# A change to a kernel

A Trainium2 kernel in raw Bass. Each change is traced through the code before it is run; then its result is given, and at the end why.

## The inputs

From the reference program:

~~~python
D_MODEL = 1024
BATCH = 1
SEQ = 512
DEPTH = 2
N_MIXERS = 2
EPS = 1e-6
SSM_EXPAND = 2
SSM_D_INNER = SSM_EXPAND * D_MODEL
SSM_HEAD_DIM = 64
SSM_HEADS = SSM_D_INNER // SSM_HEAD_DIM
SSM_GROUPS = 8
SSM_HEADS_PER_GROUP = SSM_HEADS // SSM_GROUPS
SSM_STATE = 128
SSM_CONV = 4
SSM_CHUNK = 128
SSM_BC_DIM = SSM_GROUPS * SSM_STATE
SSM_CONV_DIM = SSM_D_INNER + 2 * SSM_BC_DIM
SSM_IN_DIM = SSM_D_INNER + SSM_CONV_DIM + SSM_HEADS
ATT_HEAD_DIM = 64
ATT_Q_HEADS = D_MODEL // ATT_HEAD_DIM
ATT_KV_HEADS = 4
ATT_GQA = ATT_Q_HEADS // ATT_KV_HEADS
ATT_WIDTH = ATT_Q_HEADS * ATT_HEAD_DIM
ATT_KV_WIDTH = ATT_KV_HEADS * ATT_HEAD_DIM
ATT_IN_DIM = 2 * ATT_WIDTH + 2 * ATT_KV_WIDTH
WINDOW = 128
ATT_BLOCK = 128
ROPE_THETA = 500000.0
ROPE_DIM = ATT_HEAD_DIM // 4
N_SSM_LAYERS = (DEPTH + 1) // 2
N_ATT_LAYERS = DEPTH // 2
DEPTH_2 = 1
GDN_HEADS = 4
GDN_HEAD_DIM = 128
MLSTM_HEADS = 4
MLSTM_HEAD_DIM = 128
GDN_W = GDN_HEADS * GDN_HEAD_DIM
CONV_WIDTH = 4
GDN_CHUNK = 64
def setup_inputs(seed=0):
    out = dict(first_inputs(seed))
    for name, value in second_inputs(seed + 1).items():
        if name != "x":
            out[name + "_2"] = value
    return out
def setup_inputs(seed=0):
    import zlib
    import numpy as np
    out = dict(_drawn_inputs(seed))
    spreads = {}
    factors = {'att_sinks': 7.412,
     'norm_mix_w_2': 8.0,
     'gdn_norm_w_2': 22.122,
     'mlstm_i_bias_2': 41.374,
     'mlstm_norm_w_2': 64.0,
     'norm_xa_w_2': 22.646,
     'norm_mem_w_2': 22.414,
     'norm_ffn_w_2': 64.0,
     'peer_u_2': 2.676,
     'norm_final_w_2': 32.342}
    for name, (base, spread) in spreads.items():
        noise = np.random.default_rng([zlib.crc32(name.encode()), seed]).standard_normal(out[name].shape)
        drawn = base * np.exp(spread * noise) if base else spread * noise
        out[name] = __import__('jax').numpy.asarray(drawn.astype(out[name].dtype))
    for name, factor in factors.items():
        out[name] = (out[name] * factor).astype(out[name].dtype)
    return out
~~~

## The kernel

This version passes the check below. Parts that the changes do not touch are left out, as marked.

~~~python
from contextlib import ExitStack
import concourse.bass as bass
from concourse import mybir
F32 = mybir.dt.float32
F32R = mybir.dt.float32r
U32 = mybir.dt.uint32
I32 = mybir.dt.int32
ALU = mybir.AluOpType
ACT = mybir.ActivationFunctionType
AX = mybir.AxisListType
P = 128
SEQ = 512
TT = SEQ // P
D = 1024
# ... lines 15 to 20 left out
HEADS, HD = 32, 64
GROUPS, STATE = 8, 128
HPG = HEADS // GROUPS
CONV = 4
XS_T, BC_T = DI // P, GROUPS * STATE // P
CM_T = XS_T + 2 * BC_T
QH, KVH, AD = 16, 4, 64
QW, KVW = QH * AD, KVH * AD
HEAD_ORDER = [8 * a + 4 * b + i for a in range(2) for i in range(4) for b in range(2)]
# ... lines 30 to 32 left out
GH, GD = 4, 128
MH, MD = 4, 128
MEM = 256
XH, XD = 4, 256
# ... lines 37 to 53 left out
        _, per, base = self.turn
        assert self.n == per
        self.turn, self.n = None, base + count * per
class Machine:
# ... lines 58 to 63 left out
        self.banks = [ctx.enter_context(nc.psum_tensor(f"bank{i}", [P, 512], F32)) for i in range(8)]
# ... lines 65 to 73 left out
        self.dve_step = ctx.enter_context(nc.semaphore("dve_step"))
        self.act_step = ctx.enter_context(nc.semaphore("act_step"))
        self.pool_step = ctx.enter_context(nc.semaphore("pool_step"))
        sb = lambda n, s, d=F32: ctx.enter_context(nc.sbuf_tensor(n, s, d))
        self.ident = sb("ident", [P, P])
        self.ones = sb("ones", [P, P])
        self.zero = sb("zero", [P, 1])
        self.upto = sb("upto", [P, P])
        self.after = sb("after", [P, P])
# ... lines 83 to 85 left out
        self.floor = nc.sbuf_base
# ... lines 87 to 95 left out
    def open_parts(self, scope):
        self.parts = scope.enter_context(self.nc.sbuf_tensor(f"w_parts_{self.unit}", [P, 2, 2, UNIT], F32R))
    def at(self, kb, name, shape, dtype=F32):
        return self.nc.alloc_sbuf_tensor_at(name, shape, dtype, offset=self.floor + int(kb * 1024))
    def place_parts(self):
        self.parts = self.at(PARTS_AT, f"w_parts_{self.unit}", [P, 2, 2, UNIT], F32R)
    def steps(self, eng, sem):
        return Steps(eng, sem, self.steps_at.get(id(sem), 0))
    def keep(self, steps):
        self.steps_at[id(steps.sem)] = steps.n
# ... lines 106 to 111 left out
        at = self.ins["col_at"][name] + i
# ... lines 113 to 153 left out
        high, low = ((m.parts if parts is None else parts)[:, u % 2, x, :] for x in range(2))
# ... lines 155 to 210 left out
class NormTurn:
    def __init__(self, m, c, name, src, turned, gain, tiles, width, banks, kb, kb_diag):
        self.m, self.src, self.turned = m, src, turned
        self.gain, self.tiles, self.width, self.banks = gain, tiles, width, banks
# ... lines 215 to 218 left out
        self.sums_ready, self.mean_ready, self.rstd_ready, self.diag_ready = sem("sums"), sem("mean"), sem("rstd"), sem("diag")
# ... lines 220 to 249 left out
    def scalar_turned(self, act):
        for k in range(self.width // P):
            act.wait_ge(self.turned_in_bank, k + 1)
            act.activation(self.turned[0][:, k, :], self.banks[k % len(self.banks)][:, 0:self.tiles * P], ACT.Copy,
                           scale=self.gain(k)).then_inc(self.high_ready, 1)
# ... lines 255 to 262 left out
        self.sums = m.at(kb, name + "_sums", [P, pieces, TT])
# ... lines 264 to 307 left out
        mm = pe.transpose(self.bank(k)[:, t * P:(t + 1) * P], self.src[:, t, k * P:(k + 1) * P], self.m.ident[:, :])
# ... lines 309 to 328 left out
class PlainOut(Out):
# ... lines 330 to 334 left out
    def tensor(self, pe, before_bank=nothing, beside=nothing):
        def after(ch, kk):
# ... lines 337 to 349 left out
    def vector(self, dve, step):
        for ch in range(2):
            for t in range(TT):
                self.wait(dve, ch, t)
                here = self.m.resid[:, t, ch * 512:(ch + 1) * 512]
# ... lines 355 to 373 left out
class NormedOut(Out):
# ... lines 375 to 378 left out
        self.sums = m.at(kb + 4, name + "_sums", [P, 2, TT])
# ... lines 380 to 393 left out
    def vector(self, dve, step):
        st, y = self.stat, self.y
        dve.wait_ge(self.gain_loaded, 16)
        for ch in range(2):
            for t in range(TT):
                here = slice(ch * 512, (ch + 1) * 512)
                dve.wait_ge(self.squared, TT * ch + t + 1)
                last = dve.tensor_tensor(y[:, t, here], self.bank_of(ch, t)[:, :], self.gain_row[:, here], ALU.mult)
# ... lines 402 to 415 left out
    def scalar(self, act):
        for ch in range(2):
            for t in range(TT):
                self.wait(act, ch, t)
                act.activation(self.junk[:, t, ch * 512:(ch + 1) * 512], self.bank_of(ch, t)[:, :], ACT.Square,
                               accum_out=self.sums[:, ch, t:t + 1]).then_inc(self.squared, 1)
# ... lines 422 to 428 left out
def load_tokens(m, sp, n):
    here = slice(n * D // 4, (n + 1) * D // 4)
    sp.dma_start(m.resid[:, :, here], m.ins["x"].rearrange("(t p) d -> p t d", p=P)[:, :, here]).then_inc(m.x_loaded[n], 16)
def set_up(m):
    nc = m.nc
    with ExitStack() as c:
        const = m.sem(c, "const")
        block = c.enter_context(nc.Block())
        @block.sync
        def _(sp):
            load_tokens(m, sp, 0)
            sp.dma_start(m.cols[:, :], m.ins["cols"]).then_inc(m.cols_loaded, 16)
        @block.gpsimd
        def _(pool):
            pool.memset(m.zero[:, :], 0.0)
            pool.memset(m.ident[:, :], 0.0).then_inc(const, 1)
            pool.memset(m.ones[:, :], 1.0).then_inc(const, 1)
            pool.wait_ge(const, 2)
            pool.affine_select(out=m.ident[:, :], in_=m.ident[:, :], compare_op=ALU.not_equal, fill=1.0, base=0,
                               pattern=[[-1, P]], channel_multiplier=1)
            pool.affine_select(out=m.upto[:, :], in_=m.ones[:, :], compare_op=ALU.is_ge, fill=0.0, base=0,
                               pattern=[[1, P]], channel_multiplier=-1)
            pool.affine_select(out=m.after[:, :], in_=m.ones[:, :], compare_op=ALU.is_gt, fill=0.0, base=0,
                               pattern=[[-1, P]], channel_multiplier=1)
def mamba(m, mem_h):
    nc = m.nc
    with ExitStack() as c:
        sb = lambda n, s, d=F32: c.enter_context(nc.sbuf_tensor(n, s, d))
        dt_raw = sb("ssm_dt_raw", [P, TT, HEADS])
# ... lines 458 to 467 stand in the diff
def convolve(m, dve, step, tiles, u1, taps, bias, row, acc, silu_done, conv_done):
    tap_at = m.ins["col_at"][taps]
    dve.sem_inc(conv_done, 4)
    with dve.Fori(0, tiles // 4) as i:
        step.loop(i, 16)
        for b in range(4):
            tap = lambda n: m.cols[:, bass.ds(i * 16 + (tap_at + 4 * b + n), 1)]
            bank, half = m.banks[b][:, :], acc[:, b % 2, :]
# ... lines 476 to 489 left out
def silu_convolved(act, tiles, conved, acc, silu_done, conv_done):
    act.sem_inc(silu_done, 2)
    with act.Fori(0, tiles // 2) as i:
        for b in range(2):
            act.wait_ge(conv_done, i * 2 + (4 + b + 1))
            act.activation(conved[:, i * 2 + b, :], acc[:, b, :], ACT.Silu).then_inc(silu_done, 1)
def split_small(pool, w, parts, loaded, split):
# ... lines 497 to 499 left out
    pool.tensor_tensor(parts[:, 1, :, :], w[:, :, :], parts[:, 0, :, :], ALU.subtract).then_inc(split, 1)
class SmallOut:
    def __init__(self, m, c, name, width, banks, kb):
        self.m, self.width, self.banks = m, width, banks
# ... lines 504 to 508 left out
    def tensor(self, pe, h):
        wide, turned = self.banks
# ... lines 511 to 521 left out
    def scalar(self, act, dst, rms):
        act.wait_ge(self.done, 1)
        act.activation(self.narrow[0:self.width, :], self.banks[0][0:self.width, :], ACT.Copy).then_inc(self.copied, 1)
# ... lines 525 to 527 left out
def mamba_in(m, z_gate, conved, dt_raw, rows):
    nc, ins = m.nc, m.ins
    ZC = DI // 512
    with ExitStack() as c:
# ... lines 532 to 544 left out
        block = c.enter_context(nc.Block())
        @block.sync
        def _(sp):
            load_tokens(m, sp, 1)
            sp.dma_start(m.ring[:, 0, :], ins["weights"][0]).then_inc(m.w_loaded[0], 16)
            for n in (2, 3):
                load_tokens(m, sp, n)
            stream_weights(m, sp, RING)
            sp.dma_start(raw.w[:, :, :], ins["ssm_w_dt"]).then_inc(raw.loaded, 16)
            for n, name in enumerate(("ssm_dt_bias", "ssm_a_log", "ssm_d")):
                sp.dma_start(rows[:, n, :], m.row(name, HEADS)).then_inc(rows_loaded, 16)
            stream_weights(m, sp, 4 * ZC + CM_T)
            sp.wait_ge(rows_loaded, 48)
        @block.gpsimd
        def _(pool):
            split_weights(m, pool, 4 * ZC + CM_T)
            split_small(pool, raw.w, raw.parts, raw.loaded, raw.split)
# ... lines 562 to 581 left out
        def _(dve):
            step = m.steps(dve, m.dve_step)
            for k in range(DT):
                turn.vector(dve, k)
            rms.vector(dve, step)
            row.vector_diag(dve)
            row.vector(dve, step)
            convolve(m, dve, step, CM_T, u1, "ssm_conv_w", "ssm_conv_b", row.row[:, :], acc, silu_done, conv_done)
            m.keep(step)
        @block.scalar
        def _(act):
            act.wait_ge(m.cols_loaded, 16)
            for k in range(DT):
                turn.scalar(act, k)
            for t in range(TT):
                rms.scalar_piece(act, t, 0, junk[:, t, :])
            rms.scalar(act)
            for ch in range(ZC):
                for t in range(TT):
                    wait_tokens(m, act, u0, DT, TT, z_done, ch, t)
                    act.activation(z_gate[:, t, ch * 512:(ch + 1) * 512], m.banks[4 * (ch % 2) + t][:, :],
# ... lines 603 to 609 stand in the diff
        sb = lambda n, s, d=F32: c.enter_context(nc.sbuf_tensor(n, s, d))
        b_tok = sb("ssm_b_tok", [P, TT, GROUPS * STATE])
        dt = sb("ssm_dt", [P, TT, HEADS])
        dt_end = sb("ssm_dt_end", [P, TT, HEADS])
# ... lines 614 to 619 stand in the diff
        with ExitStack() as cb:
            sem1 = lambda n: m.sem(cb, n)
            turned, by_act, by_dve = sem1("ssm_turned"), sem1("ssm_by_act"), sem1("ssm_by_dve")
            dve_dt, act_dt, pe_dt = sem1("ssm_dve_dt"), sem1("ssm_act_dt"), sem1("ssm_pe_dt")
# ... lines 624 to 635 stand in the diff
            flat = lambda ap: ap[:, :, :].rearrange("p t h -> p (t h)")
            @block.tensor
            def _(pe):
                for j in range(N_TURN):
                    before = j - len(turn_banks)
                    if before >= 0:
                        pe.wait_ge(by_dve if dve_takes(before) else by_act, taken(before))
                    for t in range(TT):
                        mm = pe.transpose(bank_of(j)[:, t * P:(t + 1) * P], conved[:, j, t * P:(t + 1) * P], m.ident[:, :])
                    mm.then_inc(turned, 1)
                    if j == SUMS_AFTER:
# ... lines 647 to 652 stand in the diff
                def copies(first, last):
                    for j in range(first, last):
                        if dve_takes(j):
# ... lines 656 to 670 stand in the diff
                m.keep(step)
            @block.scalar
            def _(act):
                step = m.steps(act, m.act_step)
                def copies(first, last):
                    for j in range(first, last):
                        if not dve_takes(j):
                            act.wait_ge(turned, j + 1)
                            act.activation(place(j), bank_of(j)[:, :].rearrange("p (t n) -> p t n", t=TT), ACT.Copy)\
                               .then_inc(by_act, 1)
                act.wait_ge(dve_dt, 1)
                u = tmp[:, 0, :]
                step(act.activation(u, flat(dt), ACT.Abs))
                step(act.activation(u, u, ACT.Exp, scale=-1.0))
# ... lines 685 to 730 stand in the diff
                def fade_state(i):
                    ch, g = units[i]
                    if ch > 0:
                        pool.wait_ge(y_done, i + 1)
                        here = heads(state[:, g, :])
                        pool.tensor_tensor(here, here, per_head(group(whole[:, ch, :], g), HPG), ALU.mult).then_inc(faded, 1)
                for i in range(LEAD):
                    prepare(i)
# ... lines 739 to 831 stand in the diff
    with ExitStack() as c:
        turned = [m.at(33 + 32 * x, f"ssm_y_{y}", [P, XS_T, SEQ], F32R) for x, y in enumerate(("high", "low"))]
        squares = m.at(H_AT, "ssm_gate_squares", [P, TT, DI])
        h = [m.at(H_AT + 16 * x, f"att_h_{y}", [P, DT, SEQ], F32R) for x, y in enumerate(("high", "low"))]
        m.place_parts()
        kt = XS_T
        sums, extra = m.at(97, "ssm_gate_sums", [P, TT]), m.at(97.0625, "ssm_gate_extra", [P, TT])
        summed = m.sem(c, "ssm_gate_summed")
        gturn = Turn(m, c, "ssm_gturn", z_gate, turned, lambda k: m.col("ssm_gate_norm", k), lambda k: m.banks[LOWER + k % 4])
        rms = RootMean(m, c, "att_norm", 97.25, 1)
        out = NormedOut(m, c, "ssm_o", kt, turned, gturn.ready, h, lambda k: m.col("pre_norm1", k), rms, z_gate[:, :, 0:D],
# ... lines 843 to 847 left out
        block = c.enter_context(nc.Block())
        @block.sync
        def _(sp):
            out.sync(sp)
            stream_weights(m, sp, kt)
            project.sync(sp)
        @block.gpsimd
        def _(pool):
            split_weights(m, pool, kt)
            split_ahead(m, pool, RING, pause=(out.added, TT))
            split_weights(m, pool, project.units - RING)
        @block.tensor
        def _(pe):
            for k in range(kt):
                if k >= 4:
                    pe.wait_ge(gturn.ready, k - 3)
                for t in range(TT):
                    gturn.tensor(pe, k, t)
            out.tensor(pe)
            project.tensor(pe, norm_m)
# ... lines 868 to 881 left out
        def _(act):
            for k in range(kt):
                gturn.scalar(act, k)
            for t in range(TT):
                act.activation(squares[:, t, :], z_gate[:, t, :], ACT.Square, accum_out=sums[:, t:t + 1]).then_inc(summed, 1)
# ... lines 887 to 895 left out
class PlainTurn:
    def __init__(self, m, c, name, src, turned, tiles, width, banks, gain=None):
        self.gain = gain
        self.m, self.src, self.turned, self.tiles, self.width, self.banks = m, src, turned, tiles, width, banks
# ... lines 900 to 916 left out
    def scalar_turned(self, act):
        for k in range(self.width // P):
            act.wait_ge(self.turned_in_bank, k + 1)
            act.activation(self.turned[0][:, k, :], self.banks[k % len(self.banks)][:, 0:self.tiles * P], ACT.Copy,
                           scale=self.gain(k) if self.gain else 1.0)\
               .then_inc(self.high_ready, 1)
    def vector_turned(self, dve):
        for k in range(self.width // P):
            dve.wait_ge(self.high_ready, k + 1)
            bank = self.banks[k % len(self.banks)][:, 0:self.tiles * P]
            if self.gain:
                dve.scalar_tensor_tensor(self.turned[1][:, k, :], bank, self.gain(k), self.turned[0][:, k, :],
                                         ALU.mult, ALU.subtract).then_inc(self.turned_ready, 1)
# ... lines 930 to 932 left out
def attention(m, qk, v, gate, mem_h):
    nc = m.nc
    turned = m.at(73, "att_turned", [P, (QW + KVW) // P, SEQ])
    attention_core(m, qk, v, gate, turned, mem_h)
    m.clear_signals()
class AttentionIn:
# ... lines 939 to 942 left out
        self.units = self.CH * DT // 2
# ... lines 944 to 970 left out
        for ch in range(self.CH):
# ... lines 972 to 984 left out
    def vector(self, dve, step):
# ... lines 986 to 1001 left out
        for part in (c1, c2, c3):
# ... lines 1003 to 1010 left out
        for t in range(TT):
            heads = qk[:, t, :].rearrange("p (h d) -> p h d", d=AD)
# ... lines 1013 to 1021 left out
def attention_core(m, qk, v, gate, turned, mem_h):
# ... lines 1023 to 1025 left out
    with ExitStack() as c:
# ... lines 1027 to 1040 left out
        units = [(n, jj) for n in range(TT) for jj in range(4)]
        N = len(units)
# ... lines 1043 to 1053 left out
        block = c.enter_context(nc.Block())
        @block.sync
        def _(sp):
            sp.dma_start(sinks[:, :], m.row("att_sinks", QH)).then_inc(sink_loaded, 16)
            stream_weights(m, sp, N)
            sp.wait_ge(side_copied, copies_before(max(turn_after)) + 2)
            sp.dma_start(m.kept[0], mem_v[:, :, :].rearrange("p t d -> p (t d)")).then_inc(side_stored, 16)
            sp.wait_ge(side_copied, N + len(turn_after))
            sp.dma_start(m.kept[1], mem_k[:, :, :].rearrange("p k n -> p (k n)")).then_inc(side_stored, 16)
            sp.wait_ge(side_stored, 32)
        @block.gpsimd
        def _(pool):
            pool.memset(mask[:, :], 0.0).then_inc(mask_made, 1)
            pool.wait_ge(mask_made, 1)
            pool.affine_select(out=mask[:, 0:P], in_=mask[:, 0:P], compare_op=ALU.is_gt, fill=1e30, base=0,
                               pattern=[[1, P]], channel_multiplier=-1)
            pool.affine_select(out=mask[:, P:], in_=mask[:, P:], compare_op=ALU.is_ge, fill=1e30, base=0,
                               pattern=[[-1, P]], channel_multiplier=1).then_inc(mask_made, 1)
            split_weights(m, pool, N)
        @block.tensor
        def _(pe):
            def scores(u):
# ... lines 1076 to 1079 left out
                for x in range(2):
                    j = 2 * jj + x
                    for b in range(2):
                        part = slice(64 * b, 64 * b + 64)
# ... lines 1084 to 1225 left out
HC_T = 3 * GH + 2 * MH
# ... lines 1227 to 1230 left out
        sb = lambda n, s, d=F32: c.enter_context(nc.sbuf_tensor(n, s, d))
        conved = sb("hyb_conved", [P, HC_T, SEQ])
# ... lines 1233 to 1235 left out
        rows = m.at(121, "hyb_rows", [P, 4, GH])
# ... lines 1237 to 1268 left out
        block = c.enter_context(nc.Block())
        @block.sync
        def _(sp):
            out.sync(sp)
            sp.dma_start(raw.w[:, :, :], ins["hyb_w_small"]).then_inc(raw.loaded, 16)
            for n, name in enumerate(("gdn_dt_bias", "gdn_a_log", "mls_i_bias", "mls_f_bias")):
                sp.dma_start(rows[:, n, :], m.row(name, GH)).then_inc(rows_loaded, 16)
            stream_weights(m, sp, kt + CH * DT // 2 + HC_T)
        @block.gpsimd
        def _(pool):
            split_weights(m, pool, kt)
            split_ahead(m, pool, RING, pause=(out.added, TT))
            split_small(pool, raw.w, raw.parts, raw.loaded, raw.split)
            split_weights(m, pool, CH * DT // 2 + HC_T - RING)
# ... lines 1283 to 1297 left out
        def _(dve):
            step = m.steps(dve, m.dve_step)
            turn.vector_turned(dve)
            out.vector(dve, step)
            row.vector_diag(dve)
            dve.memset(v_one[:, :, :, MD:MD + 1], 1.0)
            row.vector(dve, step)
            convolve(m, dve, step, HC_T, u1, "hyb_conv_w", None, row.row[:, :], acc, silu_done, conv_done)
            dve.wait_ge(rows_loaded, 64)
            m.keep(step)
# ... lines 1308 to 1324 left out
def spread(ap, n):
    return ap.rearrange("p (k o) -> p k o", o=1).broadcast_to([ap.shape[0], ap.shape[1], n])
def again(ap, n):
    return ap.rearrange("p (o k) -> p o k", o=1).broadcast_to([ap.shape[0], n, ap.shape[1]])
def delta_net(m, c, conved, mixed, small, gates, rows, norm):
    nc = m.nc
    sb = lambda n, s, d=F32: c.enter_context(nc.sbuf_tensor(n, s, d))
# ... lines 1332 to 1337 left out
    grow = sb("gdn_grow", [P, TT * GH])
    whole = sb("gdn_whole", [P, TT * GH])
    to_end = sb("gdn_to_end", [P, TT * GH])
    tmp = sb("gdn_tmp", [P, 4, TT * GH])
    sums = sb("gdn_sums", [P, 2, TT * GH])
# ... lines 1343 to 1375 left out
    with ExitStack() as cb:
        sem = lambda n: m.sem(cb, n)
        biased, logged, la_ready, cut_ready, cum_done, cum_read = (
            sem("gdn_biased"), sem("gdn_logged"), sem("gdn_la_ready"), sem("gdn_cut_ready"), sem("gdn_cum_done"),
            sem("gdn_cum_read"))
# ... lines 1381 to 1383 left out
        kk_done, seg_done, exp_ready, w2_ready, w2_turned, far_ready, x1_ready, x1_turned, x2_copied, x2_minus = (
            sem("gdn_kk_done"), sem("gdn_seg_done"), sem("gdn_exp_ready"), sem("gdn_w2_ready"), sem("gdn_w2_turned"),
            sem("gdn_far_ready"), sem("gdn_x1_ready"), sem("gdn_x1_turned"), sem("gdn_x2_copied"), sem("gdn_x2_minus"))
# ... lines 1387 to 1396 left out
        block = cb.enter_context(nc.Block())
# ... lines 1398 to 1504 left out
        def _(dve):
# ... lines 1506 to 1553 left out
            for stage, (_lhs, _rhs, outs) in enumerate(inversion):
                for ch in range(TT):
                    bank = result(stage, ch)
                    for kind, X in outs:
                        if kind == "copy":
                            last = dve.tensor_copy(X[:, ch, :], bank)
                        else:
                            last = dve.scalar_tensor_tensor(per4(X[:, ch, :]), per4(bank), 1.0 if kind == "plus" else -1.0,
# ... lines 1562 to 1620 left out
    state = sb("gdn_state", [P, GH * GD])
# ... lines 1622 to 1624 left out
        w_done, old_done, new_ready, sum_done, new_done, state_ready, out_read = (
            sem("gdn_w_done"), sem("gdn_old_done"), sem("gdn_new_ready"), sem("gdn_state_sum_done"), sem("gdn_new_done"),
            sem("gdn_state_ready"), sem("gdn_out_read"))
        gates.place(W3, far_part)
        block = cb.enter_context(nc.Block())
# ... lines 1630 to 1632 left out
        def _(act):
            for t in range(TT - 1):
                act.wait_ge(out_read, t + 1)
                norm.scalar_squares(act, t, 0)
            gates.scalar_weights(act, m.banks[3])
            act.wait_ge(out_read, TT)
            norm.scalar_squares(act, TT - 1, 0)
# ... lines 1640 to 1695 left out
        self.m, self.small, self.rows = m, small, rows
        sb = lambda n, s: c.enter_context(m.nc.sbuf_tensor(n, s, F32))
        self.W = TT * MH
        self.tmp = sb("mls_tmp", [P, 4, self.W])
# ... lines 1700 to 1702 left out
        self.last = sb("mls_last", [MH, TT])
# ... lines 1704 to 1724 left out
        step(act.activation(u, u, ACT.Exp, scale=-1.0))
    def scalar_log(self, act):
        u = self.tmp[:, 1, :]
        act.activation(u, u, ACT.Ln, bias=1.0).then_inc(self.act_p, 1)
# ... lines 1729 to 1751 left out
        part, at_start, last = self.part, self.at_start, self.last
# ... lines 1753 to 1786 left out
        sb = lambda n, s: c.enter_context(m.nc.sbuf_tensor("hyb_hnorm_" + n, s, F32))
        self.sums, self.stat = sb("sums", [P, 2, TT, GH]), sb("stat", [P, 3, 2, TT, GH])
# ... lines 1789 to 1817 left out
        heads = slice(GH * which, GH * which + GH)
# ... lines 1819 to 1831 left out
        _, here, gate, _ = self.part(t, 0)
        flat = here.rearrange("p h d -> p (h d)")
# ... lines 1834 to 1836 left out
        src, here, gate, _ = self.part(t, 1)
# ... lines 1838 to 1843 left out
        src, here, gate, rstd = self.part(TT - 1, 1)
# ... lines 1845 to 1852 left out
    sb = lambda n, s, d=F32: c.enter_context(nc.sbuf_tensor(n, s, d))
# ... lines 1854 to 1857 left out
    state = sb("mls_state", [P, 2, MH, MD + 1])
# ... lines 1859 to 1864 left out
        kv_done, intra_done, inter_done, inter_read, out_read, state_ready = (
            sem("mls_kv_done"), sem("mls_intra_done"), sem("mls_inter_done"), sem("mls_inter_read"), sem("mls_out_read"),
            sem("mls_state_ready"))
        turned, k_ready = sem("mls_turned"), sem("mls_k_ready")
# ... lines 1869 to 1872 left out
        block = cb.enter_context(nc.Block())
# ... lines 1874 to 1955 left out
        def _(pool):
            step = m.steps(pool, m.pool_step)
            for ch in range(TT):
                pool.wait_ge(fade_ready, ch + 1)
                pool.tensor_tensor(fade[:, ch, :, :], fade[:, ch, :, :], again(m.upto[:, :], MH), ALU.mult).then_inc(low_ready, 1)
            for t in range(TT):
                norm.gpsimd_gate(pool, t)
            for t in range(TT - 1):
                norm.gpsimd(pool, step, t, t + 2)
            m.keep(step)
# ... lines 1966 to 2023 left out
        turned = [m.at(90 + 16 * x, f"hyb_turned_{y}", [P, DT, SEQ], F32R) for x, y in enumerate(("high", "low"))]
# ... lines 2025 to 2032 left out
        block = c.enter_context(nc.Block())
        @block.sync
        def _(sp):
            sp.dma_start(v_tok[:, :, :].rearrange("p t d -> p (t d)"), m.kept[0]).then_inc(kept_loaded, 16)
            sp.dma_start(k_ch[:, :, :].rearrange("p k n -> p (k n)"), m.kept[1]).then_inc(kept_loaded, 16)
            stream_weights(m, sp, 2 * DT)
            sp.wait_ge(kept_loaded, 32)
        @block.gpsimd
        def _(pool):
            split_weights(m, pool, 2 * DT)
        @block.tensor
        def _(pe):
            turn.tensor(pe)
            out.tensor(pe)
            for k in range(DT):
                pe.wait_ge(m.w_split, m.unit + 1)
                if k >= 4:
                    pe.wait_ge(q_copied, k - 3)
                column(m, pe, m.unit % RING, h, m.banks[LOWER + k % 4][:, :], out.turn.ready if k == 0 else None)\
                    .then_inc(m.w_used, 1)
                m.unit += 1
        @block.vector
        def _(dve):
            step = m.steps(dve, m.dve_step)
            turn.vector_turned(dve)
            out.vector(dve, step)
            m.keep(step)
        @block.scalar
        def _(act):
            turn.scalar_turned(act)
            out.scalar(act)
            for k in range(DT):
                act.wait_ge(m.w_used, u_q + k + 1)
                act.activation(q_ch[:, k, :], m.banks[LOWER + k % 4][:, :], ACT.Copy).then_inc(q_copied, 1)
# ... lines 2067 to 2076 left out
    units = [(t, pair) for pair in range(XH // 2) for t in range(TT)]
    N = len(units)
# ... lines 2079 to 2085 left out
        scale = m.at(37, "xa_scale", [P, 2, TT])
        high_ready = sem("xa_o_high_ready")
        scores_done, max_ready, exp_done, p_ready, turned, turn_read, out_done = (
            sem("xa_scores_done"), sem("xa_max_ready"), sem("xa_exp_done"), sem("xa_p_ready"), sem("xa_turned"),
            sem("xa_turn_read"), sem("xa_out_done"))
        block = c.enter_context(nc.Block())
        @block.gpsimd
        def _(pool):
            pool.wait_ge(exp_done, N)
            split_ahead(m, pool, AHEAD)
# ... lines 2096 to 2219 left out
    out, at = [], EARLY
# ... lines 2221 to 2252 left out
        self.chosen = m.at(28.75, "peer_chosen", [P, 2, 2, TOPK])
# ... lines 2254 to 2549 left out
        def _(sp):
            stream_weights(m, sp, DT)
            sp.dma_start(gain[0][:, :], m.row("norm_ffn", D)).then_inc(gain_loaded, 16)
            sp.dma_start(queries.keys[:, :, :], ins["peer_keys"]).then_inc(queries.keys_loaded, 16)
            stream_weights(m, sp, HP)
            sp.wait_ge(queries.scores_done, HP)
            sp.dma_start(gain[1][:, :], m.row("norm_ffn", D)).then_inc(gain_loaded, 16)
            sp.wait_ge(m.w_split, all_units)
            experts.sync(sp)
# ... lines 2559 to 2912 left out
~~~

## The check

Each version is built for the chip and then run in the instruction-level simulator with its race detector on. The run must end, and the outputs must be finite and agree with the reference within bounds. A version can fail by a data race, a semaphore race, a deadlock, NaN or inf, wrong values, a read of memory that it has not written, or a refusal by the build. The simulator fills memory that was never written with NaN and refuses most reads of bytes that still belong to an earlier tile.

## Change 1, to the kernel above

~~~diff
--- before.py
+++ after.py
@@ -458,10 +458,11 @@
         rows = sb("ssm_rows", [P, 3, HEADS])
         z_gate = sb("ssm_z_gate", [P, TT, DI])
         with ExitStack() as c2:
+            conved_kb = (nc.sbuf_base - m.floor) / 1024
             conved = c2.enter_context(nc.sbuf_tensor("ssm_conved", [P, CM_T, SEQ], F32))
             mamba_in(m, z_gate, conved, dt_raw, rows)
             xs = c2.enter_context(nc.sbuf_tensor("ssm_xs", [P, TT, DI], F32))
-            mamba_scan(m, z_gate, conved, dt_raw, rows, xs)
+            mamba_scan(m, z_gate, conved, conved_kb, dt_raw, rows, xs)
         buffers = mamba_out_attention_in(m, z_gate, mem_h)
     m.clear_signals()
     return buffers
@@ -603,7 +604,7 @@
                                    ACT.Silu, scale=rms.of(t)).then_inc(z_read, 1)
             silu_convolved(act, CM_T, conved, acc, silu_done, conv_done)
             raw.scalar(act, dt_raw, rms)
-def mamba_scan(m, z_gate, conved, dt_raw, rows, xs):
+def mamba_scan(m, z_gate, conved, conved_kb, dt_raw, rows, xs):
     nc = m.nc
     GW = HPG * HD
     with ExitStack() as c:
@@ -614,6 +615,13 @@
         a = sb("ssm_a", [P, TT, HEADS])
         grow = sb("ssm_grow", [P, TT, HEADS])
         whole = sb("ssm_whole", [P, TT, HEADS])
+        sum_neg = sb("ssm_sum_neg", [P, TT, HEADS])
+        spread_sums = m.at(conved_kb, "ssm_sum_spread", [2 * HEADS, TT, HPG, P], F32R)
+        chosen = m.at(conved_kb + 8, "ssm_chosen", [2 * HEADS, GROUPS, P], F32R)
+        halves = sb("ssm_sum_halves", [2 * HEADS, TT, P], F32R)
+        of_residue = sb("ssm_of_residue", [2 * HEADS, HPG])
+        def spread_sum(pool, ch):
+            return pool.tensor_tensor(spread_sums[:, ch, :, :], again(halves[:, ch, :], HPG), spread(of_residue[:, :], P), ALU.mult)
         b_tiles = conved[:, XS_T:XS_T + BC_T, :]
         c_tiles = conved[:, XS_T + BC_T:, :]
         every = lambda ap: ap.rearrange("p (o h) -> p o h", o=1).broadcast_to([P, TT, HEADS])
@@ -624,12 +632,17 @@
             block = cb.enter_context(nc.Block())
             N_TURN = XS_T + BC_T
             tmp = cb.enter_context(nc.sbuf_tensor("ssm_tmp", [P, 3, TT * HEADS], F32))
+            twice = cb.enter_context(nc.sbuf_tensor("ssm_sum_twice", [P, TT, 2, HEADS], F32))
+            of_group = cb.enter_context(nc.sbuf_tensor("ssm_of_group", [2 * HEADS, 3, GROUPS], F32))
+            masks_made, twice_made, sums_turned, high_made, halves_made = (
+                sem1("ssm_masks_made"), sem1("ssm_twice_made"), sem1("ssm_sums_turned"), sem1("ssm_high_made"), sem1("ssm_halves_made"))
             def place(j):
                 dst = xs if j < XS_T else b_tok
                 jj = j if j < XS_T else j - XS_T
                 return dst[:, :, jj * P:(jj + 1) * P]
-            SUMS_AFTER, EXPS_AFTER = 13, 15
-            turn_banks = [m.banks[n] for n in (0, 1, 2, 3, 5, 6, 7)]
+            SUMS_AFTER, EXPS_AFTER, SUMS_TURN_AFTER = 13, 15, 15
+            turn_banks = [m.banks[n] for n in (0, 1, 2, 3, 5, 6)]
+            sums_bank = m.banks[7]
             bank_of = lambda j: turn_banks[j % len(turn_banks)]
             dve_takes = lambda j: j < 4 or j % 2 == 0
             taken = lambda j: sum(dve_takes(n) == dve_takes(j) for n in range(j + 1))
@@ -647,6 +660,20 @@
                         pe.wait_ge(dve_dt, 3)
                         pe.matmul(m.banks[4][:, 0:P], m.upto[:, :], flat(a), start=True, stop=True)
                         pe.matmul(m.banks[4][:, P:2 * P], m.ones[:, :], flat(a), start=True, stop=True).then_inc(pe_dt, 1)
+                    if j == SUMS_TURN_AFTER:
+                        pe.wait_ge(twice_made, 1)
+                        for t in range(TT):
+                            mm = pe.transpose(sums_bank[0:2 * HEADS, t * P:(t + 1) * P],
+                                              twice[:, t, :, :].rearrange("p x h -> p (x h)"), m.ident[:, :])
+                        mm.then_inc(sums_turned, 1)
+            @block.gpsimd
+            def _(pool):
+                pool.wait_ge(masks_made, 1)
+                pool.wait_ge(turned, TT + 2)
+                pool.tensor_copy(chosen[:, :, :], spread(of_group[:, 2, :], P))
+                pool.wait_ge(halves_made, 1)
+                for ch in range(2):
+                    spread_sum(pool, ch)
             @block.vector
             def _(dve):
                 step = m.steps(dve, m.dve_step)
@@ -656,15 +683,31 @@
                             dve.wait_ge(turned, j + 1)
                             dve.tensor_copy(place(j), bank_of(j)[:, :].rearrange("p (t n) -> p t n", t=TT)).then_inc(by_dve, 1)
                 dve.tensor_tensor(dt[:, :, :], dt_raw[:, :, :], every(rows[:, 0, :]), ALU.add).then_inc(dve_dt, 1)
+                ident = m.ident[0:2 * HEADS, 0:2 * HEADS]
+                dve.tensor_reduce(of_residue[:, :], ident.rearrange("p (m r) -> p r m", r=HPG), AX.X, ALU.add)
+                step(dve.tensor_reduce(of_group[:, 0:2, :].rearrange("p x g -> p (x g)"), ident.rearrange("p (n r) -> p n r", r=HPG),
+                                       AX.X, ALU.add))
+                dve.tensor_tensor(of_group[:, 2, :], of_group[:, 0, :], of_group[:, 1, :], ALU.add).then_inc(masks_made, 1)
                 copies(0, 7)
                 dve.wait_ge(act_dt, 1)
                 step(dve.scalar_tensor_tensor(dt[:, :, :], dt[:, :, :], 0.0,
                                               tmp[:, 0, :].rearrange("p (t h) -> p t h", t=TT), ALU.max, ALU.add))
                 dve.scalar_tensor_tensor(a[:, :, :], dt[:, :, :], -1.0, every(rows[:, 1, :]), ALU.mult, ALU.mult)\
                    .then_inc(dve_dt, 2)
-                copies(7, N_TURN - 4)
+                copies(7, 13)
+                dve.wait_ge(pe_dt, 1)
+                sums = m.banks[4][:, 0:P].rearrange("p (t o h) -> p t o h", t=TT, o=1).broadcast_to([P, TT, 2, HEADS])
+                dve.tensor_copy(twice[:, :, :, :], sums).then_inc(twice_made, 1)
+                copies(13, 17)
+                dve.wait_ge(sums_turned, 1)
+                dve.tensor_copy(halves[:, :, :].rearrange("p t l -> p (t l)"), sums_bank[0:2 * HEADS, :]).then_inc(high_made, 1)
+                copies(17, 19)
+                low = halves[HEADS:, :, :].rearrange("p t l -> p (t l)")
+                dve.wait_ge(high_made, 1)
+                dve.tensor_tensor(low, sums_bank[HEADS:2 * HEADS, :], low, ALU.subtract).then_inc(halves_made, 1)
+                copies(19, N_TURN - 4)
                 dve.wait_ge(act_dt, 2)
-                dve.tensor_tensor(tmp[:, 2, :], m.banks[4][:, P:2 * P], tmp[:, 1, :], ALU.subtract).then_inc(dve_dt, 1)
+                dve.tensor_tensor(tmp[:, 2, :], m.banks[4][:, P:2 * P], flat(sum_neg), ALU.add).then_inc(dve_dt, 1)
                 copies(N_TURN - 4, N_TURN)
                 dve.wait_ge(act_dt, 3)
                 step(dve.tensor_tensor(dt_end[:, :, :], dt[:, :, :], dt_end[:, :, :], ALU.mult))
@@ -685,46 +728,52 @@
                 act.activation(rows[:, 1, :], rows[:, 1, :], ACT.Exp)
                 act.activation(u, u, ACT.Ln, bias=1.0).then_inc(act_dt, 1)
                 copies(0, EXPS_AFTER)
-                act.wait_ge(pe_dt, 1)
+                act.wait_ge(twice_made, 1)
                 act.activation(flat(grow), m.banks[4][:, 0:P], ACT.Exp)
                 act.activation(flat(whole), m.banks[4][:, P:2 * P], ACT.Exp)
-                act.activation(tmp[:, 1, :], m.banks[4][:, 0:P], ACT.Copy).then_inc(act_dt, 1)
+                act.activation(flat(sum_neg), m.banks[4][:, 0:P], ACT.Copy, scale=-1.0).then_inc(act_dt, 1)
                 copies(EXPS_AFTER, N_TURN - 2)
                 act.wait_ge(dve_dt, 4)
                 act.activation(flat(dt_end), tmp[:, 2, :], ACT.Exp).then_inc(act_dt, 1)
                 copies(N_TURN - 2, N_TURN)
                 m.keep(step)
-        x_dt = conved[:, 0:8, :].rearrange("p (b a) n -> p b (a n)", b=2)
-        x_end = conved[:, 8:16, :].rearrange("p (b a) n -> p b (a n)", b=2)
-        cut = sb("ssm_cut", [P, 2, HPG, P])
+        RING_X = GROUPS
+        x_dt, x_end = (conved[:, n:n + 4, :].rearrange("p a n -> p (a n)").rearrange("p (u w) -> p u w", w=GW) for n in (8, 12))
         cb_low = sb("ssm_cb_low", [P, 2, P])
         mix = sb("ssm_mix", [P, 2, HPG, P])
         state = sb("ssm_state", [P, GROUPS, GW])
         part = sb("ssm_part", [P, 2, GW])
         units = [(ch, g) for ch in range(TT) for g in range(GROUPS)]
         N = len(units)
-        LEAD = 2
+        LEAD = 3
+        Y_LAG, FINAL_LAG = 2, 3
         with ExitStack() as cb:
             sem1 = lambda n: m.sem(cb, n)
-            cut_ready, seg_done, decay_ready = sem1("ssm_cut_ready"), sem1("ssm_seg_done"), sem1("ssm_decay_ready")
+            seg_done, decay_ready, spread_ready = sem1("ssm_seg_done"), sem1("ssm_decay_ready"), sem1("ssm_spread_ready")
             mix_ready, y_done, y_read, state_ready = sem1("ssm_mix_ready"), sem1("ssm_y_done"), sem1("ssm_y_read"), sem1("ssm_state_ready")
-            faded, old_weighed, skip_added = sem1("ssm_faded"), sem1("ssm_old_weighed"), sem1("ssm_skip_added")
-            cb_done, x_ready, skip_ready = sem1("ssm_cb_done"), sem1("ssm_x_ready"), sem1("ssm_skip_ready")
+            faded, old_weighed, skip_added, old_added = (sem1("ssm_faded"), sem1("ssm_old_weighed"), sem1("ssm_skip_added"),
+                                                         sem1("ssm_old_added"))
+            cb_done, cb_made, x_ready, skip_ready = sem1("ssm_cb_done"), sem1("ssm_cb_made"), sem1("ssm_x_ready"), sem1("ssm_skip_ready")
             block = cb.enter_context(nc.Block())
             heads = lambda ap: ap.rearrange("p (h d) -> p h d", d=HD)
             per_head = lambda ap, n: ap.rearrange("p (h o) -> p h o", o=1).broadcast_to([P, n, HD])
             group = lambda ap, g: ap[:, g * HPG:(g + 1) * HPG]
             wide = lambda g: slice(g * GW, (g + 1) * GW)
+            seg_bank = lambda i: m.banks[i % 2]
+            cb_bank = m.banks[2][:, 0:P]
+            y_bank = lambda i: m.banks[3 + i % 3][:, 0:GW]
+            new_bank = lambda i: m.banks[3 + i % 3][:, GW:]
+            old_bank = lambda i: m.banks[6 + i % 2][:, 0:GW]
             @block.gpsimd
             def _(pool):
                 def prepare(i):
                     ch, g = units[i]
-                    if ch >= 2:
-                        pool.wait_ge(y_done, i - 2 * GROUPS + 1)
+                    if i >= RING_X:
+                        pool.wait_ge(y_done, i - RING_X + 1)
                     x = heads(xs[:, ch, wide(g)])
-                    pool.tensor_tensor(heads(x_dt[:, ch % 2, wide(g)]), x, per_head(group(dt[:, ch, :], g), HPG), ALU.mult)\
+                    pool.tensor_tensor(heads(x_dt[:, i % RING_X, :]), x, per_head(group(dt[:, ch, :], g), HPG), ALU.mult)\
                         .then_inc(x_ready, 1)
-                    pool.tensor_tensor(heads(x_end[:, ch % 2, wide(g)]), x, per_head(group(dt_end[:, ch, :], g), HPG), ALU.mult)\
+                    pool.tensor_tensor(heads(x_end[:, i % RING_X, :]), x, per_head(group(dt_end[:, ch, :], g), HPG), ALU.mult)\
                         .then_inc(x_ready, 1)
                     pool.wait_ge(x_ready, 2 * i + 2)
                     pool.tensor_tensor(x, x, per_head(group(rows[:, 2, :], g), HPG), ALU.mult).then_inc(skip_ready, 1)
@@ -739,93 +788,99 @@
                 for i in range(N):
                     if i + LEAD < N:
                         prepare(i + LEAD)
+                    if i in (1, 3):
+                        spread_sum(pool, 2 + i // 2).then_inc(spread_ready, 1)
                     fade_state(i)
             @block.tensor
             def _(pe):
-                for i in range(N + 1):
+                for i in range(N + Y_LAG):
                     if i < N:
                         ch, g = units[i]
-                        pe.wait_ge(cut_ready, i + 1)
                         if i >= 2:
                             pe.wait_ge(mix_ready, i - 1)
-                        pe.matmul(m.banks[i % 2][:, :], m.after[:, :],
-                                  cut[:, i % 2, :, :].rearrange("p h l -> p (h l)"), start=True, stop=True)\
-                          .then_inc(seg_done, 1)
+                        if g == 0 and ch >= 2:
+                            pe.wait_ge(spread_ready, ch - 1)
+                        pe.matmul(seg_bank(i)[:, :], chosen[:, g, :], spread_sums[:, ch, :, :].rearrange("p r l -> p (r l)"),
+                                  start=True, stop=True).then_inc(seg_done, 1)
                         at = slice(ch * P, (ch + 1) * P)
-                        pe.matmul(m.banks[2 + i % 2][:, 0:P], b_tiles[:, g, at], c_tiles[:, g, at],
-                                  start=True, stop=True).then_inc(cb_done, 1)
-                    if i >= 1:
-                        j = i - 1
+                        if i >= 1:
+                            pe.wait_ge(cb_made, i)
+                        pe.matmul(cb_bank, b_tiles[:, g, at], c_tiles[:, g, at], start=True, stop=True).then_inc(cb_done, 1)
+                    if i >= Y_LAG:
+                        j = i - Y_LAG
                         ch, g = units[j]
                         at = slice(ch * P, (ch + 1) * P)
-                        yb, sbk = m.banks[4 + j % 2], m.banks[6 + j % 2]
                         pe.wait_ge(mix_ready, j + 1)
                         pe.wait_ge(x_ready, 2 * j + 2)
-                        if j >= 2:
-                            pe.wait_ge(y_read, j - 1)
-                            pe.wait_ge(state_ready, j - 1)
+                        if j >= 3:
+                            pe.wait_ge(y_read, j - 2)
+                            pe.wait_ge(state_ready, j - 2)
+                        if ch > 0:
+                            pe.wait_ge(state_ready, j - GROUPS + 1)
                         for r in range(HPG):
-                            h0 = (g * HPG + r) * HD
-                            pe.matmul(yb[:, r * HD:(r + 1) * HD], mix[:, j % 2, r, :], x_dt[:, ch % 2, h0:h0 + HD],
-                                      start=True, stop=True)
+                            pe.matmul(y_bank(j)[:, r * HD:(r + 1) * HD], mix[:, j % 2, r, :],
+                                      x_dt[:, j % RING_X, r * HD:(r + 1) * HD], start=True, stop=True)
                         if ch > 0:
-                            pe.matmul(yb[:, GW:2 * GW], c_tiles[:, g, at], state[:, g, :], start=True, stop=True)
-                        pe.matmul(sbk[:, 0:GW], b_tok[:, ch, g * STATE:(g + 1) * STATE],
-                                  x_end[:, ch % 2, g * GW:(g + 1) * GW], start=True, stop=True).then_inc(y_done, 1)
+                            if j >= GROUPS + 2:
+                                pe.wait_ge(old_weighed, j - GROUPS - 1)
+                            pe.matmul(old_bank(j), c_tiles[:, g, at], state[:, g, :], start=True, stop=True)
+                        pe.matmul(new_bank(j), b_tok[:, ch, g * STATE:(g + 1) * STATE], x_end[:, j % RING_X, :],
+                                  start=True, stop=True).then_inc(y_done, 1)
             @block.scalar
             def _(act):
-                def make_cut(i):
-                    ch, g = units[i]
-                    if i >= 2:
-                        act.wait_ge(seg_done, i - 1)
-                    for r in range(HPG):
-                        h = g * HPG + r
-                        last = act.activation(cut[:, i % 2, r, :], m.upto[:, :], ACT.Copy, scale=a[:, ch, h:h + 1])
-                    last.then_inc(cut_ready, 1)
-                make_cut(0)
-                make_cut(1)
-                for i in range(N):
-                    act.wait_ge(seg_done, i + 1)
-                    act.activation(m.banks[i % 2][:, :], m.banks[i % 2][:, :], ACT.Exp).then_inc(decay_ready, 1)
-                    if i + 2 < N:
-                        make_cut(i + 2)
+                for i in range(N + FINAL_LAG):
+                    if i < N:
+                        ch, g = units[i]
+                        act.wait_ge(seg_done, i + 1)
+                        for r in range(HPG):
+                            h = g * HPG + r
+                            here = seg_bank(i)[:, r * P:(r + 1) * P]
+                            last = act.activation(here, here, ACT.Exp, bias=sum_neg[:, ch, h:h + 1])
+                        last.then_inc(decay_ready, 1)
+                    f = i - FINAL_LAG
+                    if f >= GROUPS:
+                        ch, g = units[f]
+                        act.wait_ge(y_done, f + 1)
+                        if f >= GROUPS + 2:
+                            act.wait_ge(old_added, f - GROUPS - 1)
+                        for r in range(HPG):
+                            h = g * HPG + r
+                            last = act.activation(part[:, f % 2, r * HD:(r + 1) * HD],
+                                                  old_bank(f)[:, r * HD:(r + 1) * HD], ACT.Copy, scale=grow[:, ch, h:h + 1])
+                        last.then_inc(old_weighed, 1)
             @block.vector
             def _(dve):
-                step = m.steps(dve, m.dve_step)
-                for i in range(N + 1):
+                for i in range(N + FINAL_LAG):
+                    f = i - FINAL_LAG
                     if i < N:
                         dve.wait_ge(cb_done, i + 1)
-                        step(dve.tensor_tensor(cb_low[:, i % 2, :], m.banks[2 + i % 2][:, 0:P], m.upto[:, :], ALU.mult))
+                        dve.tensor_tensor(cb_low[:, i % 2, :], cb_bank, m.upto[:, :], ALU.mult).then_inc(cb_made, 1)
+                    if f >= 0:
+                        ch, g = units[f]
+                        y = y_bank(f)
+                        dve.wait_ge(y_done, f + 1)
+                        dve.wait_ge(skip_ready, f + 1)
+                        dve.tensor_tensor(y, y, xs[:, ch, wide(g)], ALU.add).then_inc(skip_added, 1)
+                    if i < N:
                         dve.wait_ge(decay_ready, i + 1)
+                        dve.wait_ge(cb_made, i + 1)
                         if i >= 2:
                             dve.wait_ge(y_done, i - 1)
-                        dve.tensor_tensor(mix[:, i % 2, :, :], m.banks[i % 2][:, :].rearrange("p (h l) -> p h l", h=HPG),
-                                          cb_low[:, i % 2, :].rearrange("p (o l) -> p o l", o=1)
-                                          .broadcast_to([P, HPG, P]), ALU.mult).then_inc(mix_ready, 1)
-                    if i >= 1:
-                        j = i - 1
-                        ch, g = units[j]
-                        yb, sbk = m.banks[4 + j % 2], m.banks[6 + j % 2]
-                        y, old = yb[:, 0:GW], part[:, j % 2, :]
-                        dve.wait_ge(y_done, j + 1)
+                        dve.scalar_tensor_tensor(mix[:, i % 2, :, :], seg_bank(i)[:, :].rearrange("p (h l) -> p h l", h=HPG), 1.0,
+                                                 again(cb_low[:, i % 2, :], HPG), ALU.min, ALU.mult).then_inc(mix_ready, 1)
+                    if f >= 0:
+                        dve.wait_ge(skip_added, f + 1)
                         if ch > 0:
-                            dve.tensor_tensor(heads(old), heads(yb[:, GW:2 * GW]), per_head(group(grow[:, ch, :], g), HPG), ALU.mult)\
-                               .then_inc(old_weighed, 1)
-                        dve.wait_ge(skip_ready, j + 1)
-                        dve.tensor_tensor(y, y, xs[:, ch, wide(g)], ALU.add).then_inc(skip_added, 1)
+                            dve.wait_ge(old_weighed, f - GROUPS + 1)
+                            dve.tensor_tensor(y, y, part[:, f % 2, :], ALU.add).then_inc(old_added, 1)
                         if ch == 0:
-                            dve.tensor_copy(state[:, g, :], sbk[:, 0:GW]).then_inc(state_ready, 1)
+                            dve.tensor_copy(state[:, g, :], new_bank(f)).then_inc(state_ready, 1)
                         else:
-                            dve.wait_ge(faded, j - GROUPS + 1)
-                            dve.tensor_tensor(state[:, g, :], state[:, g, :], sbk[:, 0:GW], ALU.add)\
-                               .then_inc(state_ready, 1)
-                        dve.wait_ge(skip_added, j + 1)
-                        if ch > 0:
-                            dve.wait_ge(old_weighed, j - GROUPS + 1)
-                            step(dve.tensor_tensor(y, y, old, ALU.add))
+                            dve.wait_ge(faded, f - GROUPS + 1)
+                            dve.tensor_tensor(state[:, g, :], state[:, g, :], new_bank(f), ALU.add).then_inc(state_ready, 1)
+                            dve.wait_ge(old_added, f - GROUPS + 1)
                         gated = z_gate[:, ch, wide(g)]
                         dve.tensor_tensor(gated, gated, y, ALU.mult).then_inc(y_read, 1)
-                m.keep(step)
 def mamba_out_attention_in(m, z_gate, mem_h):
     nc, ins = m.nc, m.ins
     qk, v, gate = (m.at(33, "att_qk", [P, TT, QW + KVW]), m.at(53, "att_v", [P, TT, KVW]), m.at(57, "att_gate", [P, TT, QW]))
~~~

### Trace

1. The diff, hunk by hunk.
 - `mamba`: records `conved_kb` and passes it on.
 - `mamba_scan` buffers: `sum_neg`, `halves`, `of_residue` are new; `spread_sums` (64 partitions, 4×4×128 F32R, 8 KiB) and `chosen` (64 partitions, 8×128, 4 KiB) alias `conved`.
 - First block: `twice`, `of_group`, five semaphores; turn banks drop from 7 to 6, bank 7 holds turned sums; a new gpsimd body; extra vector work; `sum_neg` replaces `tmp[:, 1]`.
 - Second block: the `cut` matmul becomes `chosen`×`spread_sums`; cb in bank 2, y and new in banks 3 to 5, old in 6 and 7; x rings move to tiles 8 to 15; `LEAD` 3, `Y_LAG` 2, `FINAL_LAG` 3; ScalarE weighs old.

2. Aliasing. A `conved` tile is 512×4 = 2 KiB. `spread_sums` is tiles 0 to 3, `chosen` tiles 4 and 5. `chosen` is written after `turned` >= TT+2 = 6, so transposes j=0..5 have completed. `spread_sum` for ch 0 and 1 writes tiles 0 and 1, also covered. Ch 2 and 3 write tiles 2 and 3 in the next block, before which nothing else uses them. The x rings hold tiles 8..11 and 12..15, clear of 0..5; b_tiles start at XS_T=16. `w`=256, so 2048 elements make u=8 = `RING_X`. `conved_kb` is taken before the allocation; whether the allocator pads the base is unlisted, but a base that follows whole 32-byte sizes needs none.

3. Masks. h = 4g+r, lane 32x+h. `ident` over 64 columns rearranged `(m r) -> r m`, m=16, sums to 1 where p%4==r: `of_residue` [64,4]. `(n r) -> n r` gives 16 values, 1 where p//4==n, filling `of_group[:,0:2,:]`, x=n//8. Adding the two gives group g for both halves. `ident` was made in an earlier block. `step(...)` appears to wait for its own instruction as elsewhere (`step(act.activation(u...))` then reads u), so the add sees both. The pool waits `masks_made`; `of_residue` was issued before the stepped reduce on VectorE. Does `masks_made` cover `of_residue`? VectorE is strict FIFO and `masks_made` fires at a later instruction's completion, so it does.

4. Sums. PE writes bank 4 cumulative sums at j=13. `copies(7, 13)` in DVE needs `turned` up to 13, available before j=13. Then `pe_dt` 1, `twice` [P,TT,2,32] written, `twice_made`. The PE at j=15 waits for `twice_made`. For j=14, PE needs j=8 taken by DVE (in 7..12), and j=15 needs j=9, odd, ScalarE's, in `copies(0,15)`. ScalarE's copies(0,15) needs `turned` only to 14. No cycle there.
 Then `copies(13,17)` by DVE takes 14 and 16. j=16 has `turned` 17; PE reaches it after the j=15 block, needs j=10 taken. `sums_turned` follows j=15. `copies(17,19)` takes 18; PE at 18 needs j=12, taken. ScalarE after 15 waits `twice_made`, then copies 15, 17 and on. PE j=19 needs j=13, ScalarE's, within its first 15. j=21 needs 15, after `twice_made`. No cycle.

5. Bank 4. VectorE reads it for `twice`; ScalarE waits `twice_made`, so the two do not meet. VectorE next reads bank 4 after `act_dt` 2. The `tmp[:, 2]` value is whole + (-sum), as before. Bank 7: PE fills 64 rows of 512 columns; VectorE reads both times. Does any transpose use bank 7? `turn_banks` is (0,1,2,3,5,6), so none.
 The F32R split: high = round(s), written for all 64 lanes; low lanes 32..63 = s - high, VectorE reads with `high_made`. The subtract has in0 PSUM and in1 SBUF, both at partition 32: one PSUM input, legal. `spread_sum` on the pool reads `halves` and `of_residue`, writes F32R, all SBUF. The F32R input of the `low` subtract is rounded high, exact.
 The transpose outputs at partitions 0..63, with `twice` [128,64] as the input: a legal size. fp32 transpose of values is as used elsewhere.

6. `halves_made` is waited on by the pool before ch 0 and 1. The pool `spread_sum` output and `chosen` are then read by PE in the next block, after the block ends. Ch 2 and 3 spread in the loop at i=1 and i=3: index 2+0=2, 2+1=3. PE waits `spread_ready` >= ch-1: 1 for ch 2, 2 for ch 3. Pool instructions finish in order per core, and the increment comes from each instruction, so counts rise in order. Lane mapping: `chosen` and `spread_sums` both use 64 partitions; K=64, output M=128, N=512. The product at [m, (r l)] is the sum over lanes of chosen·spread = cum[l, h=4g+r], broadcast on m. Then exp(cum_l - cum_m) with bias `sum_neg[m]`. For l>=m this is the decay, as `after`×`cut` gave.

7. Is exp a hazard? For l<m, cum_l - cum_m is positive: a is -dt·exp(A), so the sum can be large positive within 128 tokens. exp could reach inf, and `ALU.min` with 1.0 turns inf to 1 before multiplying by `cb_low` zero. Would a simulator object to inf in PSUM? The min guards the product, and the stated rule speaks of outputs and the way. Does the exponent exceed 88? The range of `ssm_a_log` and `dt` is in left-out inputs; dt is softplus, and A in the usual 1..16 range makes 128 tokens of dt near 0.05 give about 100. The Trainium skill's ScalarE page says special inputs and saturation give per-function results; an overflow gives inf or a saturation value, and either is cut to 1. Written as fp32, inf in a bank is an intermediate; whether the check watches intermediates is not shown beyond option wording.

8. Precision. Absolute cum values near 100 split into high + low F32R give at worst about 2^-22 relative, error about 2e-5 or below; the bias is the fp32 sum. That is benign. `chosen` is 0 or 1, exact.

9. PSUM banks in the scan. seg: banks 0 and 1. PE at i waits `mix_ready` i-1, meaning unit i-2 is consumed. ScalarE follows `seg_done`; DVE follows `decay_ready`. Closed.
 cb: bank 2, PE waits `cb_made` i before writing unit i; DVE waits `cb_done` i+1. Closed. `cb_low` slot i%2: the write at i follows the mix(i-2) read through PE's wait for `mix_ready` i-1 before the cb matmul and DVE's wait for `cb_done` i+1.
 y/new: bank 3+j%3. PE for j waits `y_read` j-2 and `state_ready` j-2, both of unit j-3. For j=3 that is 1. Only DVE touches y and new. PE increments `y_done` at the last matmul, and PE matmuls complete in order, so DVE at `y_done` f+1 finds all of bank 3+f%3 written. PE is then in another bank. Closed.
 old: bank 6+j%2. PE at j=8,9 first use; j=10 waits `old_weighed` 1, unit 8. ScalarE reads after `y_done` f+1. Closed.
 start=True for several matmuls in a bank clears bits only; nothing accumulates.

10. mix slots. DVE writes mix i after `y_done` i-1 (unit i-2). DVE order in iteration i: cb, skip add of f=i-3, mix i, finish f. PE at trip i: seg i needs mix i-2; y of i-2 needs mix i-2. At i=4 DVE needs `y_done` 3, unit 2, issued in PE trip 4, needing mix 3, available from DVE trip 2 onward. PE trip 4 seg waits `mix_ready` 3 first: fine. PE y(j=3) in trip 5 waits `y_read` 1, unit 0, DVE trip 3. DVE trip 3 needs `decay_ready` 4, seg 3 in PE trip 3. Fine.
 State: j=8 in PE trip 10 waits `state_ready` 1; its own j>=3 wait gives 6. Fine. `state_ready` j-7 covers unit j-8.

11. fade. Pool waits `y_done` i+1 for ch>0, so PE has read the state for unit i, then multiplies. DVE waits `faded` f-7, and PE's next read of state[g] comes after `state_ready`. The fade reads state written by unit i-8; `y_done` i+1 implies PE waited `state_ready` for it, transitively. Does prepare with LEAD 3 deadlock? prepare(i+3) waits `y_done` i-4; fine. `x_ready` for j=i-2 comes from prepare(j), done at pool trip j-3. For ch>0 the pool at trip j-3 has passed fade(j-4), needing `y_done` j-3. Fine. Pool trip 8 fade waits `y_done` 9, with prepare(11) already issued.
 The skip product overwrites xs after `x_ready` 2i+2, and DVE waits `skip_ready`. Closed.

12. ScalarE part. Trip i handles f=i-3 after exp(i). At f=8, i=11: `y_done` 9 arises in PE trip 10. DVE's trip 11 mix needs `decay_ready` 12, issued before ScalarE's f work; DVE then waits `old_weighed` 1. Slot f%2: f=10 waits `old_added` 1 (unit 8). DVE `old_added` for f=8 in its trip 11. Closed. Last trip i=34: f=31, `y_done` 32 from PE trip 33; fine.
 The DVE y += part needs the skip add done: `skip_added` f+1. The final `y` read waits `old_added` f-7; for ch 0 it relies on `skip_added`. Read of state by the ScalarE: none.

13. DVE's `gated` multiply: y in PSUM and z_gate in SBUF; one PSUM input. The mix op has seg in PSUM, `cb_low` SBUF: legal. `old_added` fires at y += part, with part in SBUF. `m.keep(step)` was removed and no step is used, so the count stays consistent.

14. Space. `cut` 4 KiB goes; `halves` 2 KiB, `sum_neg` 0.5 KiB, `of_residue` 16 bytes come: less in the second block. In the first block the growth is 2.5 KiB plus `twice` 1 KiB and `of_group` 96 bytes, while the second block's mix, state, part, `cb_low` (4+8+2+1 KiB) are absent, so its peak is lower.

15. Odd-size buffers: `of_residue` at 16 bytes stays element-aligned. The `sums` AP broadcasts a middle size-1 dim, 4 dims in PSUM; `twice` is 4-dim. The `pool` reads `of_group` in the first block only. `of_group` and `twice` die with `cb`, and the pool's copy ended in the block.

16. Forecast: the riskiest access is the exp of positive differences, closed by `ALU.min` with 1.0 before the `cb_low` product, and the aliased `chosen`, closed by `pool.wait_ge(turned, TT + 2)`. The remaining doubt is intermediate inf and the left-out allocator detail. A pass is expected.

Verdict before the run: it passes the check (chance of passing: 73 in 100).

### Result

The version produced NaN or inf.

~~~text
NonfiniteError: dt.float32@bank0_set:[[512, 128], [1, 128]]_acted has 13 nonfinite elements, 0.079345703125%
~~~

## Trying a fix

The message reports 13 nonfinite elements in a [128, 128] result of an activation on `bank0`; 13 of 16384 is the printed 0.079345703125%. That shape is one head's `act.activation(here, here, ACT.Exp, bias=sum_neg[:, ch, h:h + 1])` on an even unit. The new matmul puts cum_l into every row m, so the exponent is cum_l - cum_m. The sums fall along the chunk, so entries with l < m get positive exponents, and some overflow. Step 7 saw this but relied on `ALU.min` in the mix, which runs after the activation has already written inf. The old `cut` and `m.after` product gave those entries exponent zero. A repair must bound the exponent before `ACT.Exp`. VectorE can form max(-cum_l, -cum_m) in place with the existing `sum_neg`; scale -1.0 then yields min(cum_l, cum_m) - cum_m, never positive.

~~~diff
--- before.py
+++ after.py
@@ -751,4 +751,5 @@
             sem1 = lambda n: m.sem(cb, n)
             seg_done, decay_ready, spread_ready = sem1("ssm_seg_done"), sem1("ssm_decay_ready"), sem1("ssm_spread_ready")
+            seg_bounded = sem1("ssm_seg_bounded")
             mix_ready, y_done, y_read, state_ready = sem1("ssm_mix_ready"), sem1("ssm_y_done"), sem1("ssm_y_read"), sem1("ssm_state_ready")
             faded, old_weighed, skip_added, old_added = (sem1("ssm_faded"), sem1("ssm_old_weighed"), sem1("ssm_skip_added"),
@@ -832,9 +833,9 @@
                     if i < N:
                         ch, g = units[i]
-                        act.wait_ge(seg_done, i + 1)
+                        act.wait_ge(seg_bounded, i + 1)
                         for r in range(HPG):
                             h = g * HPG + r
                             here = seg_bank(i)[:, r * P:(r + 1) * P]
-                            last = act.activation(here, here, ACT.Exp, bias=sum_neg[:, ch, h:h + 1])
+                            last = act.activation(here, here, ACT.Exp, scale=-1.0, bias=sum_neg[:, ch, h:h + 1])
                         last.then_inc(decay_ready, 1)
                     f = i - FINAL_LAG
@@ -854,4 +855,9 @@
                     f = i - FINAL_LAG
                     if i < N:
+                        ch, g = units[i]
+                        seg = seg_bank(i)[:, :].rearrange("p (h l) -> p h l", h=HPG)
+                        dve.wait_ge(seg_done, i + 1)
+                        dve.scalar_tensor_tensor(seg, seg, -1.0, spread(group(sum_neg[:, ch, :], g), P),
+                                                 ALU.mult, ALU.max).then_inc(seg_bounded, 1)
                         dve.wait_ge(cb_done, i + 1)
                         dve.tensor_tensor(cb_low[:, i % 2, :], cb_bank, m.upto[:, :], ALU.mult).then_inc(cb_made, 1)
~~~

Every exponent is now at most zero, so no exponential overflows, while entries with l >= m keep their value up to rounding. The bank passes from PE through VectorE to ScalarE and back, each under a wait. VectorE bounds unit i before waiting for `decay_ready`, and unit i's matmul needs only earlier mixes, so no cycle appears. The new risks are one more semaphore and a fault that the early stop hid, such as F32R precision or a race. Chance of passing: 82 in 100.

The patched version passed the check.

The run confirms that bounding the exponent before `ACT.Exp` cures the overflow and that no second fault was hidden; the patched version was not run on a chip. Each Exp now also waits for a VectorE pass over its bank. `ALU.min` with 1.0 is no longer needed to stop an inf. "needs only earlier mixes" is false: for `ch >= 2` the first unit's matmul also waits for `spread_ready`, and the PE trips before it wait for `cb_made`, `x_ready`, `y_read`, `state_ready` and `old_weighed`. All of these counts come from earlier trips, so the conclusion that no cycle appears still stands.

## Why change 1 failed

The deciding rule is the message's: an activation result must be finite when it is written, whatever a later instruction does with it. Before the change the mask stood inside the sum: `m.after` times `cut` summed only k with m < k <= l, an empty set for l < m. On a chip the min would turn inf into 1 and the zero in `cb_low` would drop it, so by the code only the checker objects; this was not run.

The trace in hindsight. Step 7 went wrong. It estimated "about 100" against a limit of 88, then closed on "The min guards the product" and "either is cut to 1". It left open whether the check watches intermediates; step 16 kept that doubt, and the trace still forecast a pass. The check lists NaN or inf as a failure of its own.

The end of step 6 is also incomplete. It says the decay is "as `after`×`cut` gave" for l>=m, but never compares the other half, where `make_cut` with `m.upto` against `m.after` had supplied a mask that `chosen` times `spread_sums` lacks. Step 16 then repeats the false closure by naming `ALU.min` as the line that closes the riskiest access. Step 2 says of tiles 2 and 3 that "nothing else uses them" before the second block; the transposes j=2 and j=3 read them in the first block, and the pool's wait for `turned` >= TT+2 there, as well as the end of that block, orders those reads before the writes. Step 8's "2^-22" for the split rests on no printed source. The slot and semaphore counts of steps 9 to 12 hold on recount.

To carry over. When a change replaces a masked sum inside an exp by a difference of running sums, check the sign and size of the exponent in the half that is masked later. A clamp or zero mask after the exp does not keep the exp's own written result finite.
